# A change to a kernel

A Trainium2 kernel in Tile. Each change is traced through the code before it is run; then its result is given, and at the end why.

## The inputs

From the reference program:

~~~python
D_MODEL = 2048
BATCH = 1
SEQ = 256
DEPTH = 1
GRID_W = 64
D_ATTN = D_MODEL // 2
HEAD_DIM = 128
N_ATTN_HEADS = D_ATTN // HEAD_DIM
WIN_R = 8
WIN_C = 16
D_REC = D_MODEL - D_ATTN
REC_BLOCKS = 8
REC_BLOCK_W = D_REC // REC_BLOCKS
CONV_W = 4
C_RG = 8.0
D_IN_PROJ = 3 * D_ATTN + 2 * D_REC
D_FF = -(-8 * D_MODEL // (3 * 256)) * 256
D_PLE = 256
EPS = 1e-6
NEG_INF = -1e9
kernel_name = "hymba_natten_rglru_sandwich_encoder"
_drawn_inputs = setup_inputs
def setup_inputs(seed: int = 0) -> dict:
    key = jax.random.key(seed)
    ks = jax.random.split(key, 32)
    f32 = jnp.float32
    def nrm(k, shape, scale):
        return jax.random.normal(k, shape, f32) * scale
    def gain(k, n):
        return 1.0 + 0.02 * jax.random.normal(k, (DEPTH, n), f32)
    u = jax.random.uniform(ks[10], (DEPTH, 2, D_REC), f32, minval=0.9, maxval=0.999)
    a0 = u ** (1.0 / C_RG)
    lam = jnp.log(a0) - jnp.log1p(-a0)
    return {
        "x": nrm(ks[0], (BATCH, SEQ, D_MODEL), 1.0),
        "p": nrm(ks[1], (DEPTH, BATCH, SEQ, D_PLE), 1.0),
        "g_mix_pre": gain(ks[2], D_MODEL),
        "w_in": nrm(ks[3], (DEPTH, D_MODEL, D_IN_PROJ), D_MODEL ** -0.5),
        "rpb": nrm(ks[4], (DEPTH, N_ATTN_HEADS, 2 * WIN_R - 1, 2 * WIN_C - 1), 0.02),
        "conv_w": nrm(ks[5], (DEPTH, CONV_W, D_REC), CONV_W ** -0.5),
        "conv_b": nrm(ks[6], (DEPTH, D_REC), 0.01),
        "w_rg_a": nrm(ks[7], (DEPTH, 2, REC_BLOCKS, REC_BLOCK_W, REC_BLOCK_W), REC_BLOCK_W ** -0.5),
        "b_rg_a": nrm(ks[8], (DEPTH, 2, D_REC), 0.01),
        "w_rg_i": nrm(ks[9], (DEPTH, 2, REC_BLOCKS, REC_BLOCK_W, REC_BLOCK_W), REC_BLOCK_W ** -0.5),
        "b_rg_i": nrm(ks[11], (DEPTH, 2, D_REC), 0.01),
        "lam": lam,
        "g_attn_out": gain(ks[12], D_ATTN),
        "g_rec_out": gain(ks[13], D_REC),
        "w_out": nrm(ks[14], (DEPTH, D_ATTN + D_REC, D_MODEL), (D_ATTN + D_REC) ** -0.5),
        "g_mix_post": gain(ks[15], D_MODEL),
        "g_ffn_pre": gain(ks[16], D_MODEL),
        "w_ffn_gate": nrm(ks[17], (DEPTH, D_MODEL, D_FF), D_MODEL ** -0.5),
        "w_ffn_up": nrm(ks[18], (DEPTH, D_MODEL, D_FF), D_MODEL ** -0.5),
        "w_ffn_down": nrm(ks[19], (DEPTH, D_FF, D_MODEL), D_FF ** -0.5),
        "g_ffn_post": gain(ks[20], D_MODEL),
        "g_ple_pre": gain(ks[21], D_MODEL),
        "w_ple_gate": nrm(ks[22], (DEPTH, D_MODEL, D_MODEL), D_MODEL ** -0.5),
        "w_ple_proj": nrm(ks[23], (DEPTH, D_PLE, D_MODEL), D_PLE ** -0.5),
        "g_ple_post": gain(ks[24], D_MODEL),
    }
def setup_inputs(seed=0):
    import zlib
    import numpy as np
    out = dict(_drawn_inputs(seed))
    spreads = {}
    factors = {'rpb': 5.932,
     'b_rg_a': 31.33,
     'b_rg_i': 8.0,
     'g_attn_out': 17.079,
     'g_rec_out': 16.081,
     'g_mix_post': 3.761,
     'g_ffn_pre': 3.951,
     'g_ffn_post': 19.011,
     'g_ple_pre': 32.015,
     'g_ple_post': 25.097}
    for name, (base, spread) in spreads.items():
        noise = np.random.default_rng([zlib.crc32(name.encode()), seed]).standard_normal(out[name].shape)
        drawn = base * np.exp(spread * noise) if base else spread * noise
        out[name] = __import__('jax').numpy.asarray(drawn.astype(out[name].dtype))
    for name, factor in factors.items():
        out[name] = (out[name] * factor).astype(out[name].dtype)
    return out
~~~

## The kernel

This version passes the check below. Parts that the changes do not touch are left out, as marked.

~~~python
from contextlib import ExitStack
import numpy as np
import concourse.bass as bass
import concourse.tile as tile
from concourse import mybir
from concourse._compat import with_exitstack
from concourse.masks import make_identity
F32 = mybir.dt.float32
F32R = mybir.dt.float32r
AF = mybir.ActivationFunctionType
ALU = mybir.AluOpType
AX = mybir.AxisListType
P = 128
S = 256
NT = S // P
D = 2048
KD = D // P
# ... lines 18 to 23 left out
N = 512
# ... lines 25 to 37 left out
    ("g_mix_pre", 16), ("g_ffn_pre", 16), ("g_ple_pre", 16),
    ("g_attn_out", 8), ("g_rec_out", 8), ("conv_w", 32), ("conv_b", 8),
    ("b_rg_a", 16), ("b_rg_i", 16), ("lam", 16),
):
# ... lines 42 to 53 stand in the diff
class Event:
    t = None
class Task:
    def __init__(self, gen, ready, late):
        self.gen, self.ready, self.sure, self.late, self.op = gen, ready, ready, late, None
class Plan:
    SEM = 0.15
    TABLE = 1.3
# ... lines 62 to 68 stand in the diff
        self.now = 0.0
    def add(self, gen, ready=0.0, late=0.0):
        t = Task(gen, ready, late)
        self.tasks.append(t)
        self._next(t)
    def _next(self, task, now=None):
        self.now = task.ready if now is None else now
        while True:
            try:
                task.op = next(task.gen)
            except StopIteration:
                self.tasks.remove(task)
                return
            if isinstance(task.op, Event) and task.op.t is not None:
                task.ready = self.now = max(task.ready, task.op.t)
                task.sure = max(task.sure, task.op.t)
                continue
            return
    def _start(self, task):
        if isinstance(task.op, Event):
# ... lines 89 to 94 left out
        eng, _, tables, take, _ = task.op
        s = max(self.clk[eng], task.ready)
        if take:
            if not self.free[take]:
                return None
            s = max(s, min(self.free[take]))
# ... lines 101 to 103 left out
    def _best(self, idle):
        best = None
        for task in list(self.tasks):
            s = self._start(task)
            if s is None:
                continue
            if not idle:
                if task.op[0] == "pe":
                    if task.sure + self.MARGIN > self.clk["pe"] or s > self.clk["pe"]:
                        continue
                elif s >= self.clk["pe"]:
                    continue
            late = task.late() if callable(task.late) else task.late
            if best is None or s + late < best[0] - 0.05:
                best = (s + late, s, task)
        return best and best[1:]
    def _run(self, s, task):
        eng, cost, tables, take, give = task.op
        if take:
            self.free[take].remove(min(self.free[take]))
# ... lines 124 to 126 left out
        self.clk[eng] = end
        task.ready = s if eng == "dma" else end + self.SEM
# ... lines 129 to 131 left out
        if give:
            self.free[give].append(task.ready)
        self._next(task, end + self.LATENCY if eng == "dma" else None)
# ... lines 135 to 146 left out
    def take(self, slot):
        while not self.free[slot]:
# ... lines 149 to 151 left out
        t = min(self.free[slot])
        self.free[slot].remove(t)
        return t
    def main(self, cost, *after, at=0.0):
        t = max([self.clk["pe"], at] + [self.reach(e) for e in after])
        self.clk["pe"] = max(t, self.clk["pe"]) + cost
# ... lines 158 to 160 left out
def act(n, tables=COPY, take=None, give=None):
    return ("act", 0.15 + 0.00082 * n, tables, take, give)
def dve(n, take=None, give=None):
# ... lines 164 to 169 stand in the diff
def layer(ctx: ExitStack, tc: tile.TileContext, a: dict, out: bass.AP):
    nc = tc.nc
    const = ctx.enter_context(tc.tile_pool(name="const", bufs=1))
    wp = ctx.enter_context(tc.tile_pool(name="wp", bufs=W_BUFS))
# ... lines 174 to 187 stand in the diff
    make_identity(nc, ident)
    ones = const.tile([P, P], F32, name="ones")
    nc.gpsimd.memset(ones, 1.0)
# ... lines 191 to 198 left out
    def split(hi, lo, src, n, give=None):
        yield act(n)
        nc.scalar.copy(hi, src)
        yield dve(n, give=give)
        nc.vector.tensor_tensor(out=lo, in0=src, in1=f32(hi), op=ALU.subtract)
    def gained_split(hi, lo, src, g, give=None):
        yield act(S)
        nc.scalar.activation(hi, src, AF.Copy, scale=g)
        yield dve(S, give=give)
        nc.vector.scalar_tensor_tensor(
            out=lo, in0=src, scalar=g, in1=f32(hi), op0=ALU.mult, op1=ALU.subtract
        )
    def transposed(e, b0, ring="sm"):
        yield pe(0.44, take=ring)
        tr = bank("tr", ring)
# ... lines 214 to 220 stand in the diff
        nc.tensor.matmul(o, lh, rl, start=False, stop=False, skip_group_check=shared)
        nc.tensor.matmul(o, ll, rh, start=False, stop=stop, skip_group_check=shared)
    def rstd_of(ss, n, dst, tmp):
        yield act(ss.shape[-1], SQRT)
        nc.scalar.activation(tmp, ss, AF.Sqrt, bias=eps, scale=1.0 / n)
        yield dve(ss.shape[-1])
        nc.vector.reciprocal(dst, tmp)
    def done(event):
        event.t = plan.now
# ... lines 230 to 235 left out
        return at.tile([P, 8, S], dt, tag=f"big{i}", name=n)
    class Act:
        def __init__(self, blocks=KD):
            self.at, self.sums, self.ev_sums = {}, {}, {}
            self.ev = [Event() for _ in range(blocks)]
        def pair(self, b):
            done(self.ev[b])
            done(self.ev[b + 1])
# ... lines 244 to 246 left out
    class Chunk:
        def __init__(self, post, before=None, late=0.0):
            self.post, self.before, self.late = post, before, late
            self.accs, self.free = None, Event()
    tiles = []
    segs = []
    def seg(chunk, w, n0, lhs, ks, first=True, last=True, after=None):
        s = (chunk, lhs, ks, first, last, after, len(tiles))
# ... lines 255 to 261 stand in the diff
            self.early = Event()
            self.units = list(zip(ks, kinds))
            self.early = Event()
# ... lines 265 to 270 stand in the diff
                        sums[i + 2 + n] = (i, n)
                        tiles.append(None)
            segs.append(self)
        def take(self, n):
            at = plan.take(self.ring[n])
            self.banks[n] = ps.tile([P, N], F32, tag=self.ring[n], name=n, bufs=ACC_BUFS)
            return at
        def give(self, *names):
            for n in names:
                plan.free[self.ring[n]].append(plan.now)
    raws, his, los = {}, {}, {}
    ev_raw, ev_hi, ev_lo = {}, {}, {}
    extra_loads = {}
    big_w = {}
    def pieces(i):
        if i in singles:
            return [slice(singles[i], 2)]
        return [slice(0, 1), slice(1, 2)] if i == 0 else [slice(0, 2)]
    uses = {}
    def used(i):
# ... lines 291 to 301 stand in the diff
                    yield dma(kb)
                    f()
# ... lines 304 to 318 stand in the diff
                if i in big_w:
                    yield big_w[i][2]
                yield act(n * N, take=None if j.start and i not in singles or i in big_w else "w")
# ... lines 322 to 333 stand in the diff
                yield ev_hi[i, j.stop]
                yield dve(n * N)
                nc.vector.tensor_tensor(
                    out=los[i][:, j, :], in0=raws[i][:, j, :], in1=f32(his[i][:, j, :]),
                    op=ALU.subtract,
                )
                done(ev_lo[i, j.stop])
# ... lines 341 to 353 stand in the diff
            yield dve(N)
            first = b_[:, 1, :] if not n else a_[:, 1, :]
            minus = b_[:, 0, :] if not n else t[:, 0, :]
            nc.vector.tensor_tensor(out=t[:, 1, :], in0=first, in1=minus, op=ALU.subtract)
            done(ev_raw[i, 2])
# ... lines 359 to 365 stand in the diff
            plan.main(6 * MM * len(ts) / NT, here, lhs.ev[kx + j], at=at)
            wh, wl = his[i], los[i]
            hi, lo = lhs.at[kx + j]
            for t in ts:
                sl = slice(t * P, (t + 1) * P)
                st, sp = start and j == 0, stop and j == 1
                nc.tensor.matmul(accs[t], hi[:, sl], wh[:, j, :], start=st, stop=False)
                nc.tensor.matmul(accs[t], hi[:, sl], wl[:, j, :], start=False, stop=False)
                nc.tensor.matmul(accs[t], lo[:, sl], wh[:, j, :], start=False, stop=sp)
            at_pe[0] = max(at_pe[0], i)
# ... lines 376 to 378 left out
    def times3(o, lh, ll, wh, wl, start, stop):
        nc.tensor.matmul(o, lh, wh, start=start, stop=False)
        nc.tensor.matmul(o, lh, wl, start=False, stop=False)
        nc.tensor.matmul(o, ll, wh, start=False, stop=stop)
# ... lines 383 to 386 left out
    def seven(i, kx, g, start, stop):
        for name, v, j, which in FORMS:
            n = i + v
            if isinstance(which, tuple):
                kk, t = which
                (hi, lo), ev = g.lhs.at[kx + kk], g.lhs.ev[kx + kk]
                hi, lo = hi[:, t * P : (t + 1) * P], lo[:, t * P : (t + 1) * P]
            else:
                (hi, lo), ev = g.lhs.sums[kx], g.lhs.ev_sums[kx]
                hi, lo = hi[:, which, :], lo[:, which, :]
            own = name[0] == "p"
            at = g.take(name) if own and start else 0.0
            plan.main(3 * MM, ev_lo[n, 2], ev, at=at)
            times3(g.banks[name], hi, lo, his[n][:, j, :], los[n][:, j, :],
                   own and start, own and stop)
            at_pe[0] = max(at_pe[0], n)
            if j:
                free_w(n)
                his.pop(n), los.pop(n)
            plan.run()
    def run_group(g, flip):
        rings = ("sm", "acc") if flip else ("acc", "sm")
        g.ring = {n: rings[n[0] == "p"] for n in ("c11", "c21", "c12", "c22", "p1", "p5", "p6", "p7")}
        i = g.i0
        strassens = [n for n, (_, kind) in enumerate(g.units) if kind == "s"]
        for n, ((_, kx), kind) in enumerate(g.units):
            if kind == "s":
                seven(i, kx, g, n == strassens[0], n == strassens[-1])
                i += 4
                if n == strassens[-1]:
                    plan.add(g.post.early(g), plan.clk["pe"] + plan.SEM)
                    plan.run()
                continue
            for c in range(2):
# ... lines 421 to 424 left out
                his.pop(i), los.pop(i)
                i += 1
        plan.add(g.post.late(g), plan.clk["pe"] + plan.SEM)
# ... lines 428 to 435 stand in the diff
    def open_chunk(chunk):
        chunk.accs = [ps.tile([P, N], F32, tag="acc", name=f"acc{t}", bufs=ACC_BUFS) for t in range(NT)]
        chunk.at = max([plan.take("acc") for _ in range(NT)])
    def run_seg(s):
        chunk, lhs, ks, first, last, after, i0 = s
# ... lines 441 to 444 left out
        for n, (_, kx) in enumerate(ks):
# ... lines 446 to 448 left out
            his.pop(i), los.pop(i)
        if last:
            if chunk.before:
                chunk.before()
            plan.add(chunk.post(chunk), plan.clk["pe"] + plan.SEM, chunk.late)
# ... lines 454 to 459 left out
    ev_xs = [Event() for _ in range(KD)]
    xn = [big(2 + t, f"xn{t}", F32).rearrange("p k s -> p (k s)") for t in range(NT)]
    ev_xn = [Event() for _ in range(2 * NT)]
    def load_xs(k, j):
        def f():
            nc.sync.dma_start(xs[k][:, j, :], a["xT"][k][:, j, :])
            done(ev_xs[2 * k + j.start])
            done(ev_xs[2 * k + j.stop - 1])
        return (128 * (j.stop - j.start), f)
    def load_xn(i):
        def f():
            t, c = i // 2, slice(i % 2 * DA, (i % 2 + 1) * DA)
            nc.sync.dma_start(xn[t][:, c], a["x"][t * P : (t + 1) * P, c])
            done(ev_xn[i])
        return (512, f)
    for k in range(KD // 2):
        for j in pieces(k):
            extra_loads.setdefault((k, j.start), []).append(load_xs(k, j))
    for i in range(2 * NT):
        extra_loads.setdefault((8 + i, 0), []).append(load_xn(i))
    def make_hT(odd):
        for k in range(odd, KD // 2, 2):
            for j in range(2):
# ... lines 483 to 487 left out
                done(hT.ev[b])
    rstd_x = const.tile([P, NT], F32, name="rstd_x")
    ev_x = Event()
# ... lines 491 to 501 left out
        yield from rstd_of(tot, D, rstd_x, const.tile([P, NT], F32, name="rt_x"))
# ... lines 503 to 595 left out
    def xr_post(hf):
        def post(ch):
# ... lines 598 to 601 left out
            for b in range(0, HB, 2):
                tr = yield from transposed(e, b)
# ... lines 604 to 614 left out
    def load_gates(b0, raw, here):
# ... lines 616 to 622 left out
        there = Event()
# ... lines 624 to 721 left out
        yield pe(0.44, take="sm")
# ... lines 723 to 725 left out
        yield act(S, SQRT, give="sm")
# ... lines 727 to 738 left out
    def gate_pair(b0, b, e, ev):
        hs, sq = t1["hs"], t1["sqr", b // 2]
        tr = yield from transposed(e, b)
# ... lines 742 to 769 left out
    def rec_norm(odd, rb):
        hs, rec_hi, rec_lo = t1["hs"], t1["rec_hi"], t1["rec_lo"]
        for b in range(2 * odd, NB, 4):
# ... lines 773 to 778 left out
            sl = slice(b, b + 2)
# ... lines 780 to 784 left out
    def qk_post(g, which):
        def post(ch):
# ... lines 787 to 791 left out
            for b in range(0, HB, 2):
                tr = yield from transposed(e, b)
# ... lines 794 to 811 left out
    def heads(g, lane):
        qh, ql, kh, kl = (t1[n] for n in ("qh", "ql", "kh", "kl"))
        pr, st = t1["pr", lane], t1["st", lane]
        for b in range(lane, HB, 2):
# ... lines 816 to 819 left out
            for t in range(NT):
                sl = slice(t * P, (t + 1) * P)
# ... lines 822 to 834 left out
            for t in range(NT):
                yield act(KW, EXP)
                nc.scalar.activation(
                    pk[:, t, :], pk[:, t, :], AF.Exp, bias=st[:, 0, t : t + 1],
                    accum_out=st[:, 1, t : t + 1],
# ... lines 840 to 848 left out
            tr = yield from transposed_p(pr)
# ... lines 850 to 855 left out
    def transposed_p(pr):
        yield pe(0.44, take="sm")
        tr = bank("tr")
# ... lines 859 to 886 left out
    def attend(g):
        ph, pl, vh, vl, sq, attnT = (t1[n] for n in ("ph", "pl", "vh", "vl", "sqa", "attnT"))
        yield ev_v[g]
        for b in range(0, HB, 2):
# ... lines 891 to 895 left out
            for c in range(2):
                sl = slice((b + c) * P, (b + c + 1) * P)
                for k in range(NT):
                    qs = slice(KEY0[k], KEY0[k] + KW)
                    mm3(po[:, c, qs], vh[:, k, sl], vl[:, k, sl], ph[:, c, k, :],
                        pl[:, c, k, :], k == 0, k == NT - 1, True)
            done(ev_pv[h // 2])
            yield act(2 * S)
            nc.scalar.activation(sq, po, AF.Square)
            yield dve(S)
            nc.vector.tensor_scalar(
                out=attnT[:, h, :], in0=po[:, 0, :], scalar1=col("g_attn_out", h), scalar2=None,
                op0=ALU.mult,
            )
            yield act(S, give="sm")
            nc.scalar.activation(
                attnT[:, h + 1, :], po[:, 1, :], AF.Copy, scale=col("g_attn_out", h + 1)
            )
            yield from add_squares(ssa, sq, h == 0)
        done(ev_att[g])
# ... lines 916 to 921 left out
        at_hi, at_lo = hT_pair("attn")
        mixT.blocks(at_hi, at_lo, 2, H - 2, 2)
        for bs in ((2, 6), (4,)):
            plan.add(attn_norm(bs, ra, at_hi, at_lo), plan.now)
    at0 = tuple(at.tile([P, 2, S], F32R, name=f"at0_{n}") for n in ("hi", "lo"))
    def attn_norm(bs, ra, at_hi, at_lo):
        attnT = t1["attnT"]
        for b in bs:
            sl = slice(b, b + 2)
            yield dve(2 * S)
            nc.vector.tensor_tensor(
                out=attnT[:, sl, :], in0=attnT[:, sl, :],
                in1=ra[:, None, :].to_broadcast([P, 2, S]), op=ALU.mult,
            )
            yield from split(at_hi[:, sl, :], at_lo[:, sl, :], attnT[:, sl, :], 2 * S)
# ... lines 937 to 939 left out
    def start_biases():
        plan.add(load_biases(), plan.clk["pe"])
# ... lines 942 to 948 left out
    t2 = {}
    def open_p2():
        for e in mixT.ev:
            plan.reach(e)
        p1_ctx.close()
# ... lines 954 to 960 stand in the diff
        for n, k in enumerate(hF.ev_sums):
# ... lines 962 to 971 stand in the diff
        g = t2["pool"].tile([P, D], F32, tag="gain", name=f"gain_{n}")
        nc.sync.dma_start(g, a[n].to_broadcast([P, D]))
        t2["gain"] = g
    def load_p2():
        yield from load_gain("g_mix_post")
        done(ev_gain["mix"])
        yield dma(256)
        here = Event()
        nc.sync.dma_start(t2["pw"], a["pT"].rearrange("(k p) s -> p k s", p=P))
# ... lines 981 to 987 stand in the diff
        pT.blocks(t2["pTh"], t2["pTl"], 0, 2)
        pT.pair(0)
    class Sub:
        def __init__(self, name, gain, gname):
            self.name, self.gname = name, gname
            self.ss = const.tile([P, NT, 4], F32, name=f"ss_{name}")
            self.chunks = [Event() for _ in range(4)]
            self.sums = [[Event() for _ in range(NT)] for _ in range(4)]
            ev_gain[name] = Event()
            self.gain = gain
        def chunk(self, c, ch, add=False):
            sl = slice(c * N, (c + 1) * N)
            mg, rs = t2["mg"], t2["pool"]
            early = ev_gain[self.name].t is None
            if add and early:
                yield ev_gain[self.name]
                early = False
            squared = [Event() for _ in range(NT)]
            for t in range(NT):
                src = ch.accs[t]
                if add:
                    yield dve(N)
                    nc.vector.tensor_tensor(out=mg[:, t, sl], in0=src, in1=mg[:, t, sl], op=ALU.add)
                    src = mg[:, t, sl]
                plan.add(self.squares(c, t, src, squared[t]), plan.now)
            for t in range(NT):
                src = mg[:, t, sl] if add else ch.accs[t]
                if early:
                    yield act(N)
                    nc.scalar.copy(mg[:, t, sl], src)
                else:
# ... lines 1019 to 1021 left out
                    nc.vector.tensor_tensor(
                        out=mg[:, t, sl], in0=src, in1=t2["gain"][:, sl], op=ALU.mult
# ... lines 1024 to 1027 left out
            if early:
                yield ev_gain[self.name]
                for t in range(NT):
                    yield dve(N)
                    nc.vector.tensor_tensor(
                        out=mg[:, t, sl], in0=mg[:, t, sl], in1=t2["gain"][:, sl], op=ALU.mult
                    )
# ... lines 1035 to 1041 stand in the diff
    def small(n, w=NT):
        return const.tile([P, w], F32, name=n)
    def next_norm(sub, nxt, rstd, ev_rstd, g_next):
        for es in sub.sums:
            for e in es:
                yield e
        n = sub.name
        tot, rt, ro = small(f"tot_{n}"), small(f"rt_{n}"), small(f"ro_{n}")
        yield dve(64)
        nc.vector.tensor_reduce(out=tot, in_=sub.ss, op=ALU.add, axis=AX.X)
# ... lines 1052 to 1059 stand in the diff
        ssh = const.tile([P, NT, 4], F32, name=f"ssh_{n}")
        for c in range(4):
            if c > 1:
                yield nxt.ev[4 * c - 8]
            for b in range(2):
                sl = slice(c * N + b * S, c * N + (b + 1) * S)
# ... lines 1066 to 1073 stand in the diff
        for c in range(4):
# ... lines 1075 to 1087 stand in the diff
    def transpose_h(b, hi, lo, nxt, gname):
        tr = yield from transposed(t2["h"], b)
        summed = b in nxt.ev_sums
        for j in range(2):
            kk = b + j
            yield from gained_split(
                hi[:, kk, :], lo[:, kk, :], tr[:, j, :], col(gname, kk),
                give="sm" if j and not summed else None,
            )
            done(nxt.ev[kk])
        if not summed:
            return
        yield act(S, take="uv")
        v = at.tile([P, 2, NT, P], F32, tag="at0_hi", name="v")
        for j in range(2):
            if j:
                yield act(S, give="sm")
            nc.scalar.activation(
                v[:, j, :, :].rearrange("p t m -> p (t m)"), tr[:, j, :], AF.Copy,
# ... lines 1107 to 1114 stand in the diff
            (0, v[:, 0, 1, :], v[:, 1, 1, :], ALU.add),
            (1, s[:, 0, :], v[:, 0, 0, :], ALU.subtract),
            (2, v[:, 0, 0, :], v[:, 0, 1, :], ALU.subtract),
# ... lines 1118 to 1121 left out
        hi, lo = x.sums[b]
        yield from split(hi, lo, s, 4 * P)
        plan.free["uv"].append(plan.now)
        done(x.ev_sums[b])
    def ple_of(c):
        if ("ple", c // 2) not in t2:
            e = t2["pool"].tile([P, HALF], F32, tag="half", name="ple1")
            t2["ple", 1] = e[:, 0 : NT * DA].rearrange("p (t d) -> p t d", t=NT)
        return t2["ple", c // 2][:, :, c % 2 * N : (c % 2 + 1) * N]
# ... lines 1131 to 1139 left out
    mix = Sub("mix", "g_mix_post", "g_ffn_pre")
    hF = Act()
    rstd_f, ev_rf = small("rstd_f"), Event()
    def sub_post(sub, c, add=False, after=None):
        def post(ch):
            if c == 3:
                plan.add(after(), plan.now)
            yield from sub.chunk(c, ch, add)
        return post
    def after_mix():
        return next_norm(mix, hF, rstd_f, ev_rf, ("ffn", "g_ffn_post"))
    R_KS = [(k, k) for k in range(8, KD, 2)]
    A_KS = [(k, k) for k in range(0, 8, 2)]
    ch = [
        Chunk(sub_post(mix, c, after=after_mix), None if c else open_p2) for c in range(4)
# ... lines 1155 to 1163 left out
    ffn = Sub("ffn", "g_ffn_post", "g_ple_pre")
    hP = Act()
    rstd_p, ev_rp = small("rstd_p"), Event()
    es = {}
    class Gated:
        def __init__(self, mid, kk0):
            self.mid, self.kk0 = mid, kk0
        def early(self, g):
            bk = g.banks
            yield act(N, take="mid")
# ... lines 1174 to 1189 left out
        def late(self, g):
# ... lines 1191 to 1196 left out
            ):
# ... lines 1198 to 1200 left out
                if n[2] == "1":
                    plan.add(self.silu(t, gated[t]), plan.now)
            for t in range(NT):
                yield gated[t]
                yield dve(N)
                nc.vector.scalar_tensor_tensor(
                    out=e[:, t, :], in0=u[t], scalar=rstd_f[:, t : t + 1], in1=e[:, t, :],
                    op0=ALU.mult, op1=ALU.mult,
                )
            plan.free["uv"].append(plan.now)
            for b in range(0, 4, 2):
                tr = yield from transposed(e, b, g.ring["c11"])
                if b == 2:
                    plan.free["mid"].append(plan.now)
                kk = self.kk0 + b
                i, j = divmod(kk, 8)
                hi, lo = self.mid.tiles(i)
                yield from split(
                    hi[:, j : j + 2, :], lo[:, j : j + 2, :], tr, 2 * S, give=g.ring["c11"]
                )
                self.mid.pair(kk)
        def silu(self, t, ev):
            yield ev_rf
            yield act(N, SILU)
            nc.scalar.activation(
                self.e[:, t, :], self.e[:, t, :], AF.Silu, scale=rstd_f[:, t : t + 1]
            )
            done(ev)
    class Mid(Act):
# ... lines 1230 to 1232 left out
        def tiles(self, i):
# ... lines 1234 to 1238 left out
    def down_post(part, c):
        def post(ch):
            sl = slice(c * N, (c + 1) * N)
            mg = t2["mg"]
            for t in range(NT):
                if part == 0:
                    yield act(N)
                    nc.scalar.copy(mg[:, t, sl], ch.accs[t])
                else:
                    yield dve(N)
                    nc.vector.tensor_tensor(
                        out=mg[:, t, sl], in0=ch.accs[t], in1=mg[:, t, sl], op=ALU.add
# ... lines 1251 to 1253 left out
    def after_ffn():
        return next_norm(ffn, hP, rstd_p, ev_rp, ("ple", "g_ple_post"))
    hF.ev_sums = {k: Event() for k, kind in zip(ORDER, KINDS) if kind == "s"}
    parts = ((0, 4), (4, 8), (8, 11))
    for part, (f0, f1) in enumerate(parts):
        mid = Mid(f"mid{part}")
# ... lines 1260 to 1265 stand in the diff
            seg(Chunk(post), "w_ffn_down", c * N, mid,
                [(f0 * 4 + k, k) for k in range(0, (f1 - f0) * 4, 2)],
                after=(lambda: load_sqrt()) if last and c == 3 else None)
# ... lines 1269 to 1275 left out
    def load_sqrt():
        plan.add(preload(AF.Sqrt, SQRT), plan.clk["pe"])
    def ple_piece(c, ch, t, then=None):
# ... lines 1279 to 1292 stand in the diff
    def gated_post(c):
        def post(ch):
            yield ev_rp
            yield ev_gain["ple"]
# ... lines 1297 to 1300 left out
    ends = [Event() for _ in range(NT)]
    def finish(t, ch):
        yield from ple_piece(3, ch, t, SQRT)
        tot, rt, ro = small(f"tote{t}", 1), small(f"rte{t}", 1), small(f"roe{t}", 1)
        yield dve(16)
        nc.vector.tensor_reduce(out=tot, in_=ple.ss[:, t, :], op=ALU.add, axis=AX.X)
        yield from rstd_of(tot, D, ro, rt)
        if t == 0:
            yield from preload(AF.Sigmoid, SIG)
        h, mg = t2["h"], t2["mg"]
        for c0, c1 in ((0, 256), (256, 768), (768, 1408), (1408, 2048)):
# ... lines 1312 to 1321 stand in the diff
        seg(Chunk(gated_post(c)), "w_ple_gate", c * N, hP, KS)
    seg(last, "w_ple_gate", 3 * N, hP, KS)
    for i in range(len(tiles)):
        uses[i] = 1
        for j in pieces(i):
            for ev in (ev_raw, ev_hi, ev_lo):
                ev[i, j.stop] = Event()
    for i, (i0, n) in sums.items():
# ... lines 1330 to 1333 left out
    keep.update(range(i0, i0 + 8))
# ... lines 1335 to 1342 left out
    ev_big = Event()
    for n in range(4):
        big_w[i0 + n] = (big_part(n, 0), big_part(n, 1), ev_big)
# ... lines 1346 to 1352 stand in the diff
    plan.add(decay())
    with tc.manual_schedule():
        flip = False
        for n, s in enumerate(segs[:-1]):
            if isinstance(s, Group):
                run_group(s, flip)
                flip = not flip
                continue
            run_seg(s)
            if n == 9:
                ev_in.t = plan.clk["pe"]
            if n == len(segs) - 5:
                ev_big.t = plan.clk["pe"]
        chunk, lhs, ks, _, _, _, i0 = segs[-1]
        open_chunk(chunk)
        for t in range(NT):
            order = list(range(8)) if t == 0 else [4, 5, 6, 7, 0, 1, 2, 3]
            for n, m in enumerate(order):
                products(i0 + m, ks[m][1], lhs, chunk.accs, [t], n == 0, n == 7, chunk.at)
            plan.add(finish(t, chunk), plan.clk["pe"] + plan.SEM)
# ... lines 1373 to 1375 left out
    assert not plan.tasks, [t.op for t in plan.tasks]
def kernel(**inputs):
# ... lines 1378 to 1382 left out
    vecs = np.concatenate([x[n].reshape(w, P) for n, (_, w) in VEC_COLS.items()]).T
# ... lines 1384 to 1410 left out
    for n in ("g_mix_post", "g_ffn_post", "g_ple_post"):
# ... lines 1412 to 1424 left out
~~~

## The check

Each version is built for the chip and then run in the instruction-level simulator with its race detector on. The run must end, and the outputs must be finite and agree with the reference within bounds. A version can fail by a data race, a semaphore race, a deadlock, NaN or inf, wrong values, a read of memory that it has not written, or a refusal by the build. The simulator fills memory that was never written with NaN and refuses most reads of bytes that still belong to an earlier tile. Tile gives a tile its slot at its first write; tiles of one tag take their slots in the order in which the code first writes them, while other ready work may be reordered; a deadlock over slots is found when the kernel is built. The race detector takes semaphore waits and drains, with what follows from them, as order. Queue order serves between TensorE's matmuls and transposes, except in the row-tile case below; on another engine it does not order a compute instruction's write after an earlier compute instruction's read, whatever the distance. It also counts as data races, when nothing orders them, two engines on one PSUM bank and 32-partition quadrant, reads included; two matmuls from different row tiles of one tiling mode into one bank and quadrant; and two Pool instructions in which different Q7 cores both read or both write the same 16 partitions, the cores being counted from each operand's start partition. A wait on an engine's compute instruction covers its earlier compute instructions. Most reads of SBUF or PSUM bytes last written under another tensor's name are refused, padding included.

## Change 1, to the kernel above

~~~diff
--- before.py
+++ after.py
@@ -42,12 +42,16 @@
     VEC_COLS[_n] = (_at, _w)
     _at += _w
 NVEC = _at
-W_BUFS = 5
+W_BUFS = 6
 R_BUFS = 4
 T_BUFS = 2
+W_MORE = 1
 ACC_BUFS = 4
 SM_BUFS = 4
 LATE = 0.8
+MM = 0.2267
+ADDED = 3.0
+LANDED = 2.5
 KINDS = "ppspspsp"
 HALF = max(2 * KINDS.count("s") * 4 * P, 2 * 1024)
 ORDER = (0, 2, 4, 6, 8, 10, 12, 14)
@@ -62,7 +66,7 @@
     LATENCY = 2.0
     MARGIN = 0.4
     def __init__(self, **slots):
-        self.clk = {"act": 0.0, "dve": 0.0, "pe": 0.0, "dma": 0.0}
+        self.clk = {"act": 0.0, "dve": 0.0, "pe": 0.0, "dma": 0.0, "sum": 0.0}
         self.free = {k: [0.0] * n for k, n in slots.items()}
         self.tables = None
         self.tasks = []
@@ -164,6 +168,8 @@
     return ("dve", 0.08 + 0.00104 * n, None, take, give)
 def pe(cost, take=None, give=None):
     return ("pe", cost, None, take, give)
+def added(kb):
+    return ("sum", kb / 512 * ADDED, None, None, None)
 def dma(kb, take=None):
     return ("dma", kb / 340.0, None, take, None)
 @with_exitstack
@@ -174,14 +180,32 @@
     at = ctx.enter_context(tc.tile_pool(name="at", bufs=1))
     ps = ctx.enter_context(tc.tile_pool(name="ps", bufs=4, space=bass.MemoryType.PSUM))
     plan = Plan(
-        wr=R_BUFS, w=W_BUFS, ts=T_BUFS, acc=ACC_BUFS, sm=SM_BUFS, ev=1, mid=2, bt=2, uv=1
+        wr=R_BUFS, w=W_BUFS, ts=0, acc=ACC_BUFS, sm=SM_BUFS, ev=1, mid=2, bt=2, uv=1
     )
     def f32(t):
         return t.bitcast(F32)
     def bank(name, ring="sm"):
         return ps.tile([P, 2, S], F32, tag=ring, name=name, bufs=SM_BUFS)
-    def raw_tile():
-        return wp.tile([P, 2, N], F32, tag="wr", name="wr", bufs=R_BUFS)
+    r_slots = [(lambda n=n: wp.tile([P, 2, N], F32, tag=f"wr{n}", name="wr", bufs=1))
+               for n in range(R_BUFS)]
+    w_slots = [(lambda n=n: [wp.tile([P, 2, N], F32R, tag=f"{x}{n}", name=x, bufs=1)
+                             for x in ("wh", "wl")])
+               for n in range(W_BUFS)]
+    slots = {"w": w_slots, "wr": r_slots, "ts": []}
+    lent, asked, slot_of = {x: [] for x in slots}, set(), {}
+    ev_back = {x: Event() for x in slots}
+    def from_slot(which, i):
+        slot_of[which, i] = slots[which].pop(0)
+        return slot_of[which, i]()
+    def to_slot(which, i, t):
+        slot = slot_of.pop((which, i))
+        if which in asked and slot in lent[which]:
+            lent[which].remove(slot)
+            if not lent[which]:
+                ev_back[which].t = t
+            return
+        slots[which].append(slot)
+        plan.free[which].append(t)
     vec = const.tile([P, NVEC], F32, name="vec")
     nc.scalar.dma_start(vec, a["vecs"])
     ident = const.tile([P, P], F32, name="ident")
@@ -214,7 +238,8 @@
         for b in range(2):
             for t in range(NT):
                 sl = slice((b0 + b) * P, (b0 + b + 1) * P)
-                nc.tensor.transpose(tr[:, b, t * P : (t + 1) * P], e[:, t, sl], ident)
+                src = e[t][:, sl] if isinstance(e, list) else e[:, t, sl]
+                nc.tensor.transpose(tr[:, b, t * P : (t + 1) * P], src, ident)
         return tr
     def mm3(o, lh, ll, rh, rl, start, stop, shared=False):
         nc.tensor.matmul(o, lh, rh, start=start, stop=False, skip_group_check=shared)
@@ -255,7 +280,7 @@
         for k, _ in ks:
             tiles.append((w, k, n0))
         segs.append(s)
-    singles, sums = {}, {}
+    singles, sums, by_dma = {}, {}, set()
     class Group:
         def __init__(self, w, n0, lhs, ks, kinds, post):
             self.lhs, self.post, self.banks, self.i0 = lhs, post, {}, len(tiles)
@@ -265,6 +290,7 @@
             for (k, _), kind in self.units:
                 i = len(tiles)
                 tiles.extend((w[c], k, n0[c]) for c in range(2))
+                by_dma.update({"d": (i, i + 1), "e": (i + 1,), "c": (i,)}.get(kind, ()))
                 if kind == "s":
                     singles[i + 1] = 1
                     for n in range(2):
@@ -291,11 +317,13 @@
         uses[i] -= 1
         if not uses[i]:
             raws.pop(i)
-            plan.free["ts" if i in sums else "wr"].append(plan.now)
+            to_slot("ts" if i in sums else "wr", i, plan.now)
     def load_stream():
         for i, tile_of in enumerate(tiles):
             if tile_of is None:
                 continue
+            if i == last_lent[0]:
+                want_back("wr")
             w, k, n0 = tile_of
             for j in pieces(i) if i not in singles else [slice(0, 2)]:
                 for kb, f in extra_loads.get((i, j.start), ()):
@@ -304,15 +332,18 @@
                 n = j.stop - j.start
                 yield dma(256 * n, take=None if j.start else "wr")
                 if not j.start:
-                    raws[i] = raw_tile()
+                    raws[i] = from_slot("wr", i)
                 nc.sync.dma_start(raws[i][:, j, :], a[w][n0 // N, k // 2][:, j, :])
                 done(ev_raw[i, j.stop])
-    at_hi, at_lo, at_pe = [0], [0], [0]
+    at_hi, at_lo, at_sum, at_pe = [0], [0], [0], [0]
     def lateness(at):
         return LATE if at[0] - at_pe[0] >= 2 else -LATE
     def hi_stream():
         for i in range(len(tiles)):
             at_hi[0] = i
+            if i == last_lent[0]:
+                want_back("w")
+                plan.add(give_back(), plan.now)
             for j in pieces(i):
                 n = j.stop - j.start
                 yield ev_raw[i, j.stop]
@@ -322,12 +353,25 @@
                 if i in big_w:
                     his[i], los[i] = big_w[i][0](), big_w[i][1]()
                 elif not j.start or i in singles:
-                    his[i] = wp.tile([P, 2, N], F32R, tag="wh", name="wh")
-                    los[i] = wp.tile([P, 2, N], F32R, tag="wl", name="wl")
+                    his[i], los[i] = from_slot("w", i)
                 nc.scalar.copy(his[i][:, j, :], raws[i][:, j, :])
                 done(ev_hi[i, j.stop])
+            if i in by_dma:
+                yield act(2 * N)
+                nc.scalar.activation(los[i], f32(his[i]), AF.Copy, scale=-1.0)
+                plan.add(add_raw(i), plan.now)
+    def add_raw(i):
+        yield added(512)
+        nc.gpsimd.dma_start(los[i], raws[i], accum_op=ALU.add)
+        landed = Event()
+        landed.t = plan.now + LANDED
+        yield landed
+        done(ev_lo[i, 2])
+        used(i)
     def lo_stream():
         for i in range(len(tiles)):
+            if i in by_dma:
+                continue
             at_lo[0] = i
             for j in pieces(i):
                 n = j.stop - j.start
@@ -341,13 +385,15 @@
             used(i)
     def sum_stream():
         for i, (i0, n) in sums.items():
-            at_lo[0] = max(at_lo[0], i - 1)
+            at_sum[0] = i
+            if i == max(sums):
+                asked.add("ts")
             if not n:
                 yield ev_raw[i0, 2]
                 yield ev_raw[i0 + 1, 2]
             a_, b_ = raws[i0], raws[i0 + 1]
             yield dve(N, take="ts")
-            raws[i] = t = sum_tile()
+            raws[i] = t = from_slot("ts", i)
             first = b_[:, 0, :] if not n else b_[:, 1, :]
             minus = a_[:, 0, :] if not n else raws[i - 1][:, 0, :]
             nc.vector.tensor_tensor(out=t[:, 0, :], in0=first, in1=minus, op=ALU.subtract)
@@ -359,7 +405,6 @@
             if n:
                 for u in (i0, i0 + 1, i - 1):
                     used(u)
-    MM = 0.216
     def products(i, kx, lhs, accs, ts, start, stop, at=0.0):
         for j in range(2):
             here = ev_lo[i, j + 1] if (i, j + 1) in ev_lo else ev_lo[i, 2]
@@ -428,8 +473,8 @@
         plan.run()
     def free_w(i):
         if i not in keep:
-            plan.free["w"].append(plan.clk["pe"])
-    keep = set()
+            to_slot("w", i, plan.clk["pe"])
+    keep, last_lent = set(), [None]
     def release(chunk):
         done(chunk.free)
         plan.free["acc"] += [plan.now] * NT
@@ -954,7 +999,7 @@
         rs = ctx.enter_context(tc.tile_pool(name="rs", bufs=1))
         t2["pool"] = rs
         t2["mg"] = rs.tile([P, NT, D], F32, name="mg")
-        t2["h"] = rs.tile([P, NT, D], F32, name="h")
+        h_tiles()
         t2["ple", 0] = rs.tile([P, NT, DA], F32, name="ple0")
         sums_f = rs.tile([P, HALF], F32R, tag="half", name="sums_f")
         sums_f = sums_f.rearrange("p (w k n m) -> p w k n m", w=2, n=4, m=P)
@@ -962,10 +1007,18 @@
             hF.sums[k] = (sums_f[:, 0, n, :, :], sums_f[:, 1, n, :, :])
         t2["pTh"] = rs.tile([P, 2, S], F32R, name="pTh")
         t2["pTl"] = rs.tile([P, 2, S], F32R, name="pTl")
-        t2["pw"] = rs.tile([P, 2, S], F32, name="pw")
+        t2["pw"] = rs.tile([P, 2, S], F32, tag="junk", name="pw", bufs=1)
+        for n in range(W_MORE):
+            w_slots.append(lambda n=n: [
+                rs.tile([P, 2, N], F32R, tag=f"{x}_{n}", name=x, bufs=1) for x in ("wh", "wl")
+            ])
+            plan.free["w"].append(plan.clk["pe"])
         plan.add(load_p2(), plan.clk["pe"])
+    def h_tiles():
+        t2["h"] = [t2["pool"].tile([P, D], F32, tag=f"h{t}", name=f"h{t}") for t in range(NT)]
     pT = Act(2)
-    ev_h = Event()
+    ev_h, ev_h2 = Event(), Event()
+    ev_hs = {"mix": ev_h, "ffn": ev_h2}
     ev_gain = {}
     def load_gain(n):
         yield dma(1024)
@@ -981,7 +1034,7 @@
         done(here)
         for t in range(NT):
             yield dma(1024)
-            nc.sync.dma_start(t2["h"][:, t, :], a["x"][t * P : (t + 1) * P, :])
+            nc.sync.dma_start(t2["h"][t], a["x"][t * P : (t + 1) * P, :])
         done(ev_h)
         yield here
         yield from split(t2["pTh"], t2["pTl"], t2["pw"], 2 * S)
@@ -1035,7 +1088,7 @@
             done(self.chunks[c])
         def squares(self, c, t, src, ev):
             yield act(N)
-            junk = t2["pool"].tile([P, N], F32, tag="junk", name="junk", bufs=2)
+            junk = t2["pool"].tile([P, N], F32, tag="junk", name="junk", bufs=1)
             nc.scalar.activation(junk, src, AF.Square, accum_out=self.ss[:, t, c : c + 1])
             done(ev)
             done(self.sums[c][t])
@@ -1052,8 +1105,12 @@
         yield from rstd_of(tot, D, ro, rt)
         for e in sub.chunks:
             yield e
-        plan.add(next_gain(g_next, plan.now), plan.now)
-        yield ev_h
+        if n == "mix":
+            lend_gain()
+            plan.add(gain_back(), plan.now)
+        else:
+            plan.add(next_gain(g_next, plan.now), plan.now)
+        yield ev_hs[n]
         h, mg = t2["h"], t2["mg"]
         hi, lo = hT_pair(f"hT_{n}")
         nxt.blocks(hi, lo, 0, KD)
@@ -1066,8 +1123,8 @@
                 for t in range(NT):
                     yield dve(S)
                     nc.vector.scalar_tensor_tensor(
-                        out=h[:, t, sl], in0=mg[:, t, sl], scalar=ro[:, t : t + 1],
-                        in1=h[:, t, sl], op0=ALU.mult, op1=ALU.add,
+                        out=h[t][:, sl], in0=mg[:, t, sl], scalar=ro[:, t : t + 1],
+                        in1=h[t][:, sl], op0=ALU.mult, op1=ALU.add,
                     )
                 plan.add(transpose_h(4 * c + 2 * b, hi, lo, nxt, sub.gname), plan.now)
         yield nxt.ev[13]
@@ -1075,13 +1132,44 @@
             sl = slice(c * N, (c + 1) * N)
             for t in range(NT):
                 yield act(N)
-                junk = t2["pool"].tile([P, N], F32, tag="junk", name="junk", bufs=2)
-                nc.scalar.activation(junk, h[:, t, sl], AF.Square, accum_out=ssh[:, t, c : c + 1])
+                junk = t2["pool"].tile([P, N], F32, tag="junk", name="junk", bufs=1)
+                nc.scalar.activation(junk, h[t][:, sl], AF.Square, accum_out=ssh[:, t, c : c + 1])
         tot, rt = small(f"toth_{n}"), small(f"rth_{n}")
         yield dve(64)
         nc.vector.tensor_reduce(out=tot, in_=ssh, op=ALU.add, axis=AX.X)
         yield from rstd_of(tot, D, rstd, rt)
         done(ev_rstd)
+        if n == "mix":
+            plan.add(lend_h(h), plan.now)
+    kept = ctx.enter_context(tc.tile_pool(name="kept", bufs=1, space=bass.MemoryType.DRAM))
+    def lend_h(h):
+        t2["kept"] = [kept.tile([P, D], F32, name=f"kept{t}") for t in range(NT)]
+        for t in range(NT):
+            yield dma(1024)
+            nc.sync.dma_start(t2["kept"][t], h[t])
+        there = Event()
+        there.t = plan.now + LANDED
+        yield there
+        rs = t2["pool"]
+        w = rs.tile([P, 2, 2, N], F32R, tag="h0", name="lent_w")
+        r = rs.tile([P, 2, 2, N], F32, tag="h1", name="lent_r")
+        lend("w", [(w[:, 0, :, :], w[:, 1, :, :])])
+        lend("wr", [r[:, n, :, :] for n in range(2)])
+    def lend_gain():
+        t = t2["pool"].tile([P, 2, 2, N], F32, tag="gain", name="lent_t")
+        lend("ts", [t[:, n, :, :] for n in range(2)])
+    def give_back():
+        yield ev_back["w"]
+        yield ev_back["wr"]
+        h_tiles()
+        for t in range(NT):
+            yield dma(1024)
+            nc.sync.dma_start(t2["h"][t], t2["kept"][t])
+        done(ev_h2)
+    def gain_back():
+        yield ev_back["ts"]
+        yield from load_gain("g_ffn_post")
+        done(ev_gain["ffn"])
     def next_gain(g, ready):
         yield from load_gain(g[1])
         done(ev_gain[g[0]])
@@ -1107,8 +1195,21 @@
                 scale=col(gname, b + j),
             )
         yield from act_sums(nxt, b, v)
-    def sum_tile():
-        return t2["pool"].tile([P, 2, N], F32, tag="ts", name="ts", bufs=T_BUFS)
+    def lend(which, tiles):
+        for t in tiles:
+            slot = lambda t=t: t
+            lent[which].append(slot)
+            slots[which].append(slot)
+            plan.free[which].append(plan.now)
+    def want_back(which):
+        asked.add(which)
+        for slot in list(slots[which]):
+            if slot in lent[which]:
+                slots[which].remove(slot)
+                plan.free[which].remove(max(plan.free[which]))
+                lent[which].remove(slot)
+        if not lent[which]:
+            done(ev_back[which])
     def act_sums(x, b, v):
         s = at.tile([P, 4, P], F32, tag="at0_lo", name="s")
         for n, i0, i1, op in (
@@ -1260,6 +1361,7 @@
         for f in range(f0, f1):
             Group(("w_ffn_gate", "w_ffn_up"), (f * N, f * N), hF,
                   [(k, k) for k in ORDER], KINDS, Gated(mid, (f - f0) * 4))
+        last_lent[0] = len(tiles)
         for c in range(4):
             last = part == len(parts) - 1
             post = sub_post(ffn, c, True, after_ffn) if last else down_post(part, c)
@@ -1279,14 +1381,14 @@
         sl = slice(c * N, (c + 1) * N)
         rs = t2["pool"]
         yield act(N, SIG)
-        e = rs.tile([P, N], F32, tag="sg", name="sg", bufs=2)
+        e = rs.tile([P, NT, N], F32, tag="mid", name="sg", bufs=2)[:, 0, :]
         nc.scalar.activation(e, ch.accs[t], AF.Sigmoid, scale=rstd_p[:, t : t + 1])
         if then:
             yield from preload(AF.Sqrt, then)
         yield dve(N)
         nc.vector.tensor_tensor(out=e, in0=e, in1=ple_of(c)[:, t, :], op=ALU.mult)
         yield act(N)
-        junk = rs.tile([P, N], F32, tag="junk", name="junk", bufs=2)
+        junk = rs.tile([P, N], F32, tag="junk", name="junk", bufs=1)
         nc.scalar.activation(junk, e, AF.Square, accum_out=ple.ss[:, t, c : c + 1])
         yield dve(N)
         nc.vector.tensor_tensor(out=t2["mg"][:, t, sl], in0=e, in1=t2["gain"][:, sl], op=ALU.mult)
@@ -1312,10 +1414,10 @@
             sl = slice(c0, c1)
             yield dve(c1 - c0)
             nc.vector.scalar_tensor_tensor(
-                out=h[:, t, sl], in0=mg[:, t, sl], scalar=ro, in1=h[:, t, sl],
+                out=h[t][:, sl], in0=mg[:, t, sl], scalar=ro, in1=h[t][:, sl],
                 op0=ALU.mult, op1=ALU.add,
             )
-            nc.sync.dma_start(out[t * P : (t + 1) * P, sl], h[:, t, sl])
+            nc.sync.dma_start(out[t * P : (t + 1) * P, sl], h[t][:, sl])
         done(ends[t])
     last = Chunk(None)
     for c in range(3):
@@ -1346,7 +1448,7 @@
     plan.add(load_stream())
     plan.add(hi_stream(), late=lambda: lateness(at_hi))
     plan.add(lo_stream(), late=lambda: lateness(at_lo))
-    plan.add(sum_stream(), late=lambda: lateness(at_lo))
+    plan.add(sum_stream(), late=lambda: lateness(at_sum))
     plan.add(make_hT(0), late=-2 * LATE)
     plan.add(make_hT(1), late=-2 * LATE)
     plan.add(norm_x())
~~~

### Trace

1. The hunks in order.
 - Constants: W_BUFS 5→6; W_MORE, MM, ADDED, LANDED added.
 - Plan: a "sum" clock; `added`; `ts=0`.
 - Slots: tags `wr{n}`, `wh{n}`, `wl{n}` at bufs=1; from_slot/to_slot.
 - transposed: accepts a list.
 - Group: `by_dma`.
 - Streams: from_slot, want_back, give_back, add_raw; sum_stream asks for "ts" back.
 - free_w: uses to_slot.
 - open_p2: tags h0/h1, pw under tag "junk", one more w slot.
 - load_p2: h per tile.
 - squares: junk bufs 2→1.
 - next_norm: lends gain and h; DRAM tiles kept0/1.
 - lend/want_back added; last_lent set.
 - ple_piece: sg under tag "mid".
 - finish: h[t].
 - sum_stream: own lateness.

2. Does the accumulating DMA run? `by_dma.update({"d": ..., "e": ..., "c": ...}.get(kind, ()))` is keyed by kind, and KINDS is "ppspspsp". Only p and s occur, so by_dma stays empty, and `add_raw` and the ACT negation never issue.

3. Space in rs, per partition: h 16 KiB as before; ts −8; pw and two junk tiles were 2+4, now 2; sg −4; W_MORE +8. The change is −8 KiB. wp gains 8 KiB (one more wh/wl pair). Phase 2 nets zero. Phase 1 grows by 8 KiB and its total cannot be formed.

4. Shapes of shared tags: lent_w is 2·2·512·4 = 8192 bytes, equal to h0's 2048·4. lent_r and lent_t also match. sg is allocated [P, NT, N], 4 KiB, and only `[:, 0, :]` is written and read. pw is 2·256·4 = 2048 bytes, equal to junk. No engine gets an illegal operand: the lent F32R pair is written by ACT and DVE, and the lent F32 tiles by DMA and DVE.

5. h lent and returned. lend_h stores h[t] to kept, then makes tiles on h0/h1. Can a transpose of h still be untraced then? next_norm waits `nxt.ev[13]` only, leaving blocks 14 and 15. After it come eight ACT squares, rstd, two 1024 KB DMAs and LANDED, and only then can a lent slot be written. PE has no other work than hF, so those transposes are traced within that span. give_back waits for both ev_back events, makes new h tiles and loads kept. Each kept row was stored whole, under its own DRAM tile. `yield ev_hs[n]` makes the ffn norm wait for ev_h2. This closes on the printed order.

6. Slot counts. Each `take` removes a free time, and `_run` resumes the generator at once, which pops one slot. want_back removes one slot and one free time per idle lent slot; to_slot retires the busy ones. For "w", lent slots serve tiles before last_lent, and kept tiles lie in the final segments, so every lent w slot comes back through free_w.

7. "ts" starts empty. Does the first sum block the mix stage? The sums belong to the FFN groups, behind every w_out tile. lend_gain follows all `sub.chunks`, so the mix gain's readers are already traced. It then lends two slots.

8. The last ts trip. At `i == max(sums)` the code does `asked.add("ts")` before `yield dve(N, take="ts")`. One slot is held by i−1, which i itself reads. The other may still be held by the previous unit's second sum. If so, its to_slot sees asked, drops it from lent and returns without appending, and the take for i can never succeed. If lo_stream finished that earlier sum first, the slot is in the list and the take works. After i−1's first half op, lo_stream's turn on DVE usually falls before the second half. This is possible, not certain.

9. pw shares the single "junk" slot. Writers in phase 2: `nc.scalar.activation(junk, src, AF.Square, ...)` in squares, and the DMA of pT into `t2["pw"]`. Readers: `split(t2["pTh"], t2["pTl"], t2["pw"], 2 * S)`. Between the pw DMA and that split stand two `yield dma(1024)` for h. Does a junk first write fall in between? If it does, junk's slot waits for pw's release, pw's release waits for the split's ACT copy, and that copy sits behind junk on the same ACT queue in the manual order.

10. Times. open_p2 runs when chunk 0's last matmul is planned, so chunk 0's two squares come at about +0.15 µs, ahead of pw. load_p2: gain is 1024/340 = 3.0 µs, pw 0.75, each h 3.0. Weight tiles interleave at 512/340 = 1.5 µs per PE tile time of 12·0.2267 = 2.72 µs. A hand run: weight 0–1.5, gain 1.5–4.5, two weights to 7.5, pw 7.5–8.25, weight to 9.75, h0 to 12.75, weights, h1 to about 18. The split therefore comes near +18 µs.

11. When does chunk 1 end? R_KS and A_KS have four units each, so a half segment is 4·2.72 = 10.9 µs. The seg calls for w_out are left out. With both R halves first and then both A halves, as the two lists and four acc banks suggest, chunk 1 ends at about +10.9 µs, and its squares write junk between pw's DMA (about 8) and the split (about 18). With whole chunks it ends at +21.8 µs, after the split.

12. Do the squares wait for anything that would hold them past the split? `squares` yields only `act(N)`, and sub.chunk adds it at once with `plan.now`, even when the gain is early. Nothing printed ties junk to pw: the plan has no slot for "junk", and `bufs=1` leaves no second slot. Before the change pw had its own memory and junk had two slots, so such a crossing cost nothing.

13. sg on "mid": both Gated readers of "mid" precede the ple stage, so the slot turns over with its readers already traced.

14. Weighing. Memory contents and order look sound: the h round trip through DRAM is closed by ev_h2. Two slot cycles remain: pw against junk, probable under the likely segment order, and the lost ts slot, possible. Both would show as waiting that never ends, found when the kernel is built. Because the deciding seg lines are left out, the forecast is a deadlock with real doubt.

Verdict before the run: it deadlocks (chance of passing: 45 in 100).

### Result

The version deadlocked.

~~~text
DeadlockException: Deadlock detected!
Tile junk_2795 (needed by I-2796, InstActivation from kernel.py::1092) is waiting for a slot of tag 'junk' (without tag= or offset=, a tile's tag is its name) of pool 'rs' (bufs=1); all of that tag's slots are held by pw_2700.
Tile wr_2830 (needed by I-2831, InstDMACopy from kernel.py::336) is waiting for a slot of tag 'wr2' of pool 'wp' (bufs=1); all of that tag's slots are held by wr_2754.
If the tiles on a line above must be live at the same time, raise bufs= for their tag or give some of them another tag.
  line 1521, in kernel: with tile.TileContext(nc) as tc:
~~~

## Trying a fix

Step 9 found it, with step 11's half-segment order: `junk_2795`, first written by I-2796 in `squares`, needs the single `junk` slot that `pw_2700` holds until its split. `wr_2830` likely waits behind that ACT stall. `pw` can borrow idle `ple0`. Step 8's early `asked.add("ts")` is moved too.

~~~diff
--- before.py
+++ after.py
@@ -387,6 +387,4 @@
         for i, (i0, n) in sums.items():
             at_sum[0] = i
-            if i == max(sums):
-                asked.add("ts")
             if not n:
                 yield ev_raw[i0, 2]
@@ -395,4 +393,6 @@
             yield dve(N, take="ts")
             raws[i] = t = from_slot("ts", i)
+            if i == max(sums):
+                asked.add("ts")
             first = b_[:, 0, :] if not n else b_[:, 1, :]
             minus = a_[:, 0, :] if not n else raws[i - 1][:, 0, :]
@@ -1008,5 +1008,5 @@
         t2["pTh"] = rs.tile([P, 2, S], F32R, name="pTh")
         t2["pTl"] = rs.tile([P, 2, S], F32R, name="pTl")
-        t2["pw"] = rs.tile([P, 2, S], F32, tag="junk", name="pw", bufs=1)
+        t2["pw"] = t2["ple", 0][:, :, 0:S]
         for n in range(W_MORE):
             w_slots.append(lambda n=n: [
~~~

Only ACT scratch tiles now use `junk`, and `pw` adds no bytes: it is a view of `ple0`, whose results need the split `pT` first. At the last ts take both lent slots are busy, so both retire through `to_slot`. The risks are a left-out early use of `ple0`, and a later fault in the lent tiles that this deadlock hid. The first is unlikely; the second carries most of the doubt. Chance of passing: 72 in 100.

The patched version passed the check.

The run confirms that `pw` on `ple0` cures the fault; the patched version was not run on a chip. The half-segment order in the cause, and the forecast's claim that `ple0`'s results need the split pT, are guesses at left-out lines. The `asked.add("ts")` hunk was not tested alone. The patch gives up only `pw`'s place on `junk`; a tag of its own would break the same wait, for 2 KiB more, but whether that fits was not tried.

## Why change 1 failed

The rule comes from the message: a tag's slot must be released before its next tile can be written. Under `manual_schedule` each engine keeps the order of the code, so that release must not depend on an instruction that stands later on the waiting engine. The plan does not guard this, because it has no "junk" slot. Before the change pw had its own tag and junk had two slots.

On a chip. The build stops while the instructions are being ordered, so no program exists and nothing reaches a chip.

The trace in hindsight. The forecast was right, and steps 9 to 12 decided it. The crossing in step 11 rested on left-out segment lines. The message settles that a junk write met a held pw, but neither that order of segments nor step 10's times.

Step 9's list of writers is incomplete: `next_norm` and `ple_piece` also write junk tiles, but later, so the forecast does not rest on them.

The failing run likely got past step 8's lost ts slot: the message points at `with tile.TileContext(nc) as tc:`, where the ordering is done after the code is traced, and a sum that never got its slot would likely have stopped the trace at `assert not plan.tasks` or before. Step 14 is therefore likely wrong to count that loss as a slot cycle that shows in the same way as the first: the plan, and not Tile's ordering, would have run out of slots. In the patched version the line stands after the take, so the order cannot arise.

To carry over. When two tiles are put on one single-slot tag under a manual order, check whether any use of the first tile, or anything that such a use waits for on whatever engine, can stand behind the second tile's first write in that write's queue, above all when the planner does not count that tag.
